# A change to a kernel

A Trainium2 kernel in raw Bass. Each change is traced through the code before it is run; then its result is given, and at the end why.

## The inputs

From the reference program:

~~~python
D_MODEL = 1024
BATCH = 1
SEQ = 1024
DEPTH = 1
N_META = 16
CHUNK = 128
HGRN_HEADS = 4
HGRN_HEAD_DIM = 128
HGRN_WIDTH = HGRN_HEADS * HGRN_HEAD_DIM
CONV_GROUPS = 4
CONV_WIDTH_CH = 512
CONV_K = 3
MIX_WIDTH = HGRN_WIDTH + CONV_WIDTH_CH
IN_PROJ_WIDTH = 4 * HGRN_WIDTH + 3 * CONV_WIDTH_CH
N_EXPERTS = 64
TOP_K = 8
EXPERT_FF = 256
SHARED_FF = 256
ROUTED_SCALE = 2.5
EXPERT_BLOCK = 128
EPS = 1e-6
kernel_name = 'hymba_hgrn2_shortconv_moe'
_drawn_inputs = setup_inputs
def setup_inputs(seed: int = 0) -> dict:
    key = jax.random.key(seed)
    ks = jax.random.split(key, 20)
    nrm = jax.random.normal
    return {
        'x': nrm(ks[0], (BATCH, SEQ, D_MODEL), jnp.float32),
        'meta_tokens': nrm(ks[1], (N_META, D_MODEL), jnp.float32),
        'norm_mix_g': 1.0 + 0.02 * nrm(ks[2], (DEPTH, D_MODEL), jnp.float32),
        'w_in': nrm(ks[3], (DEPTH, D_MODEL, IN_PROJ_WIDTH), jnp.float32) * D_MODEL ** -0.5,
        'lb_table': 0.5 * nrm(ks[4], (DEPTH + 1, HGRN_WIDTH), jnp.float32),
        'hgrn_norm_g': 1.0 + 0.02 * nrm(ks[5], (DEPTH, HGRN_WIDTH), jnp.float32),
        'conv_w': nrm(ks[6], (DEPTH, CONV_K, CONV_WIDTH_CH), jnp.float32) * CONV_K ** -0.5,
        'conv_norm_g': 1.0 + 0.02 * nrm(ks[7], (DEPTH, CONV_WIDTH_CH), jnp.float32),
        'w_out': nrm(ks[8], (DEPTH, MIX_WIDTH, D_MODEL), jnp.float32) * MIX_WIDTH ** -0.5,
        'norm_ffn_g': 1.0 + 0.02 * nrm(ks[9], (DEPTH, D_MODEL), jnp.float32),
        'w_router': nrm(ks[10], (DEPTH, D_MODEL, N_EXPERTS), jnp.float32) * D_MODEL ** -0.5,
        'router_bias': 0.01 * nrm(ks[11], (DEPTH, N_EXPERTS), jnp.float32),
        'w_gate_e': nrm(ks[12], (DEPTH, N_EXPERTS, D_MODEL, EXPERT_FF), jnp.float32) * D_MODEL ** -0.5,
        'w_up_e': nrm(ks[13], (DEPTH, N_EXPERTS, D_MODEL, EXPERT_FF), jnp.float32) * D_MODEL ** -0.5,
        'w_down_e': nrm(ks[14], (DEPTH, N_EXPERTS, EXPERT_FF, D_MODEL), jnp.float32) * EXPERT_FF ** -0.5,
        'w_gate_s': nrm(ks[15], (DEPTH, D_MODEL, SHARED_FF), jnp.float32) * D_MODEL ** -0.5,
        'w_up_s': nrm(ks[16], (DEPTH, D_MODEL, SHARED_FF), jnp.float32) * D_MODEL ** -0.5,
        'w_down_s': nrm(ks[17], (DEPTH, SHARED_FF, D_MODEL), jnp.float32) * SHARED_FF ** -0.5,
        'norm_final_g': 1.0 + 0.02 * nrm(ks[18], (D_MODEL,), jnp.float32),
    }
def setup_inputs(seed=0):
    import zlib
    import numpy as np
    out = dict(_drawn_inputs(seed))
    spreads = {}
    factors = {}
    for name, (base, spread) in spreads.items():
        noise = np.random.default_rng([zlib.crc32(name.encode()), seed]).standard_normal(out[name].shape)
        drawn = base * np.exp(spread * noise) if base else spread * noise
        out[name] = __import__('jax').numpy.asarray(drawn.astype(out[name].dtype))
    for name, factor in factors.items():
        out[name] = (out[name] * factor).astype(out[name].dtype)
    return out
~~~

## The kernel

This version passes the check below. Parts that the changes do not touch are left out, as marked.

~~~python
import concourse.bass as bass
from concourse import mybir
from contextlib import ExitStack
F32 = mybir.dt.float32
F32R = mybir.dt.float32r
I32 = mybir.dt.int32
ALU = mybir.AluOpType
ACT = mybir.ActivationFunctionType
P = 128
D = 1024
KT = D // P
T = 1024
TT = T // P
META = 16
# ... lines 15 to 17 left out
E_N = 64
TOPK = 8
# ... lines 20 to 27 stand in the diff
ROUTED_SCALE = 2.5
COL_Q, COL_F, COL_I, COL_GB, COL_CV = 0, HW, 2 * HW, 3 * HW, 5 * HW
# ... lines 30 to 32 left out
        self.engine, self.sem, self.base, self.k = engine, sem, 0, 0
# ... lines 34 to 39 left out
        self.steps, self.base, self.k = steps, i * steps + self.start, 0
    def leave(self, turns):
        assert self.k == self.steps, (self.k, self.steps)
        self.base, self.k = self.start + turns * self.steps, 0
def bcast(ap, n):
    return ap.rearrange("p (a o) -> p a o", o=1).to_broadcast([ap.shape[0], ap.shape[1], n])
# ... lines 46 to 48 left out
def setup(nc, ctx, ins, K):
    def sb(name, shape, dt=F32):
        return ctx.enter_context(nc.sbuf_tensor(name, shape, dt))
# ... lines 52 to 59 stand in the diff
    K.eps = sb("eps", [P, 1])
    cv = 2 * HEADS * ALL
    K.XHP, K.WQ = shared(nc, (("xT_high", [P, cv]), ("wq_parts", [P, 2, D])))
    K.XH = K.XHP[:, 0:KT * T].rearrange("p (t n) -> p t n", t=KT)
    K.place = sb("place", [P, 2 * 3 * KT * FF])
    K.WR = [[K.place[:, (3 * i + k) * KT * FF:(3 * i + k + 1) * KT * FF] for k in range(3)] for i in range(2)]
def phase_norm(nc, ins, K):
    x = ins["x"].rearrange("b (j p) n -> p (b j) n", p=P)
    with ExitStack() as ctx:
        def sb(name, shape, dt=F32):
            return ctx.enter_context(nc.sbuf_tensor(name, shape, dt))
        xt = sb("xt", [P, TT + 1, D])
# ... lines 72 to 77 left out
        sem = lambda n: ctx.enter_context(nc.semaphore(n))
# ... lines 79 to 104 left out
        def _(pool):
            pool.memset(K.ident[:, :], 0.0).then_inc(s_c0, 1)
# ... lines 107 to 112 left out
        def _(act):
            act.wait_ge(s_c, 3)
            def root(c):
# ... lines 116 to 126 left out
                act.activation(rstd[0:n, j:j + 1], ss[0:n, j:j + 1], ACT.Sqrt, bias=K.eps[0:n, 0:1], scale=1.0 / D).then_inc(s_rt, 1)
            def high(c):
                act.wait_ge(s_ev, c + 1)
                cols = slice((c - 1) * P, c * P)
                act.activation(K.XH[:, :, cols], K.xT[:, :, META + cols.start:META + cols.stop], ACT.Copy).then_inc(s_hi, 1)
            root(0)
            for c, j in enumerate(order):
# ... lines 134 to 139 left out
                act.activation(xs[c % 2][0:n, :], xt[0:n, j, :], ACT.Copy, scale=rstd[0:n, j:j + 1]).then_inc(s_xs, 1)
# ... lines 141 to 144 left out
        def _(dve):
# ... lines 146 to 150 left out
            def low(c):
                dve.wait_ge(s_hi, c)
                cols = slice((c - 1) * P, c * P)
                dve.tensor_tensor(K.XL[:, :, cols], K.xT[:, :, META + cols.start:META + cols.stop],
                                  K.XH[:, :, cols].bitcast(F32), ALU.subtract).then_inc(s_lo, 1)
# ... lines 156 to 172 left out
        def _(pe):
            pe.wait_ge(s_c, 3)
            for c, j in enumerate(order):
# ... lines 176 to 179 left out
                rows = xs[c % 2][0:n, :].rearrange("p (k t) -> p t k", t=KT)
# ... lines 181 to 183 left out
def phase_mix(nc, ctx_out, ins, K):
# ... lines 185 to 188 left out
    K.QO = keep("QO", [P, HEADS, T])
    K.CV = K.place[:, 0:2 * HEADS * ALL].rearrange("p (c t) -> p c t", t=ALL)
    K.ng = keep("ng", [P, 2, HEADS])
    with ExitStack() as ctx:
        def sb(name, shape, dt=F32):
            return ctx.enter_context(nc.sbuf_tensor(name, shape, dt))
        def ps(name, shape):
            return ctx.enter_context(nc.psum_tensor(name, shape, F32))
        sem = lambda n: ctx.enter_context(nc.semaphore(n))
# ... lines 198 to 252 left out
        def _(sp):
# ... lines 254 to 260 left out
            with sp.Fori(0, L1) as i:
                for s, col in ((0, COL_F), (1, COL_Q)):
                    sp.wait_ge(s_wfree[s], i + 1)
                    sp.sem_inc(s_t, 1)
                    sp.dma_start(wbuf[s][:, :, :], w_in[:, :, bass.ds(i * P + col, P)]).then_inc(s_w[s], 16)
            with sp.Fori(0, L2) as i:
                for s, col in ((2, COL_CV), (3, COL_GB)):
                    sp.wait_ge(s_wfree[s], i + 1)
                    sp.sem_inc(s_t, 1)
                    sp.dma_start(wbuf[s][:, :, :], w_in[:, :, bass.ds(i * P + col, P)]).then_inc(s_w[s], 16)
# ... lines 271 to 307 left out
        def _(pe):
# ... lines 309 to 328 left out
            def project(s, b, base):
                cols = slice(512 * b, 512 * b + 512)
# ... lines 331 to 363 left out
            with pe.Fori(0, L2) as i:
# ... lines 365 to 381 left out
                def pieces():
                    for s, blk, k in ((2, 0, 1), (2, 1, 2), (3, 0, 3), (3, 1, 4)):
# ... lines 384 to 386 left out
                        cols = slice(META + 512 * blk, META + 512 * blk + 512)
# ... lines 388 to 434 left out
        def _(act):
            for k in range(NI):
                pair = slice(2 * k, 2 * k + 2)
                act.activation(WI[0][:, pair, :], wi[:, pair, :], ACT.Copy).then_inc(s_wsh, 1)
# ... lines 439 to 461 left out
            def exp_z(n, turn):
                act.wait_ge(s_zz, turn)
                act.activation(EZ[:, :, 0:n], Z[:, :, 0:n], ACT.Exp, scale=-1.0).then_inc(s_ez, 1)
            def log_f(n, turn):
                act.wait_ge(s_fv, turn)
# ... lines 467 to 475 left out
            def turn(i, ahead):
# ... lines 477 to 484 left out
                act.copy(QS[:, :, :], K.QO[:, :, bass.ds(i * P, P)]).then_inc(s_cp, 1)
                act.copy(VC[:, :, :].rearrange("p h v -> p (h v)"), VT[:, bass.ds(i, 1), :]).then_inc(s_cp, 1)
# ... lines 487 to 509 left out
                act.copy(K.QO[:, :, bass.ds(i * P, P)], o_ps[:, :, :]).then_inc(s_oev, 1)
# ... lines 511 to 514 left out
        def _(dve):
            step = Chain(dve, s_d)
            tt, ts, stt = nc.vector.tensor_tensor, nc.vector.tensor_scalar, nc.vector.scalar_tensor_tensor
            for k in range(NI):
                pair = slice(2 * k, 2 * k + 2)
                dve.wait_ge(s_wsh, k + 1)
                tt(WI[1][:, pair, :], wi[:, pair, :], WI[0][:, pair, :].bitcast(F32), ALU.subtract).then_inc(s_wsl, 1)
# ... lines 522 to 524 left out
            tt(lbw[:, 1, :], lbt[:, 1, :], lbw[:, 4, :], ALU.subtract).then_inc(s_lbx, 1)
# ... lines 526 to 533 left out
            def sigmoid(n, turn):
                dve.wait_ge(s_ez, turn)
                step(ts(SG[:, :, 0:n], EZ[:, :, 0:n], 1.0, None, ALU.add))
                step(nc.vector.reciprocal(SG[:, :, 0:n], SG[:, :, 0:n]))
            def gate(n):
                step(tt(FV[:, :, 0:n], SG[:, :, 0:n], bcast(oml, n), ALU.mult))
                step(tt(SG[:, :, 0:n], EZ[:, :, 0:n], SG[:, :, 0:n], ALU.mult))
                tt(FV[:, :, 0:n], FV[:, :, 0:n], bcast(lb, n), ALU.add).then_inc(s_fv, 1)
            def sums(n, turn):
                step(tt(KK[:, :, 0:n], SG[:, :, 0:n], bcast(oml, n), ALU.mult))
                dve.wait_ge(s_lf, turn)
# ... lines 545 to 554 left out
            with dve.Fori(0, L1) as i:
                for s in range(2):
                    dve.wait_ge(s_wsh, i * 2 + (NI + s + 1))
                    dve.sem_inc(s_t, 1)
                    tt(WS[s][1], wbuf[s], WS[s][0].bitcast(F32), ALU.subtract).then_inc(s_wsl, 1)
# ... lines 560 to 580 left out
            def turn(i, ahead):
# ... lines 582 to 587 left out
                def logs(l):
# ... lines 589 to 593 left out
                    tt(d1, b1, ref, ALU.subtract).then_inc(s_dd, 1)
                def factors(l):
# ... lines 596 to 599 left out
                    tt(w1, w1, halves(QS[:, :, :], half)[1], ALU.mult).then_inc(s_ww, 1)
# ... lines 601 to 646 left out
def phase_out(nc, ins, K, h2_d, xn2_d):
# ... lines 648 to 650 left out
    with ExitStack() as ctx:
        def sb(name, shape, dt=F32):
            return ctx.enter_context(nc.sbuf_tensor(name, shape, dt))
        def ps(name, shape):
            return ctx.enter_context(nc.psum_tensor(name, shape, F32))
        sem = lambda n: ctx.enter_context(nc.semaphore(n))
# ... lines 657 to 663 left out
        Y = [sb(f"Y{i}", [P, 2 * HEADS, P]) for i in range(2)]
        SQ = sb("SQ", [P, 2 * HEADS, P])
        RT = [sb(f"RT{i}", [P, 2 * HEADS, P]) for i in range(2)]
# ... lines 667 to 672 left out
        s_wo, s_c, s_z = [sem(f"wo_in{i}") for i in range(2)], sem("gffn_in"), sem("zero_row")
# ... lines 674 to 676 left out
        s_y, s_op, s_h2 = sem("mixed"), sem("out_projected"), sem("residual_added")
# ... lines 678 to 682 left out
        K.wr = tail[:, 0:KT * E_N].rearrange("p (t n) -> p t n", t=KT)
        K.bias = tail[:, KT * E_N:(KT + 1) * E_N]
# ... lines 685 to 687 left out
        def _(sp):
# ... lines 689 to 692 left out
            sp.dma_start(gffn[:, :], ins["norm_ffn_g"].to_broadcast([P, D])).then_inc(s_c, 16)
            sp.dma_start(K.wr, ins["w_router"].rearrange("l (p t) n -> p (l t) n", t=KT)).then_inc(s_w, 16)
            sp.dma_start(K.bias, ins["router_bias"].to_broadcast([P, E_N])).then_inc(s_w, 16)
            sp.wait_ge(s_z, 1)
# ... lines 697 to 710 left out
        def _(pool):
            pool.memset(zrow[:, :], 0.0).then_inc(s_z, 1)
        @block.tensor
        def _(pe):
# ... lines 715 to 722 left out
            def turn(j):
# ... lines 724 to 726 left out
                rows = X2[j % 2][:, :].rearrange("p (k t) -> p t k", t=KT)
# ... lines 728 to 732 left out
            for j in range(TT):
                pe.wait_ge(s_y, j + 1)
# ... lines 735 to 749 left out
        def _(act):
# ... lines 751 to 755 left out
            def roots(j):
                act.wait_ge(s_ms, j + 1)
                if j >= 2:
                    act.wait_ge(s_y, j - 1)
# ... lines 760 to 776 left out
            for j in range(TT):
# ... lines 778 to 785 left out
                act.activation(sh[:, TT + j:TT + j + 1], sh[:, j:j + 1], ACT.Sqrt, bias=K.eps[:, 0:1], scale=1.0 / D).then_inc(s_r2, 1)
# ... lines 787 to 790 left out
        def _(dve):
            step = Chain(dve, s_d)
            tt, stt = nc.vector.tensor_tensor, nc.vector.scalar_tensor_tensor
            for h in range(HEADS):
                dve.wait_ge(s_sig, h + 1)
                stt(G[:, h, :], G[:, h, :], K.ng[:, 0, h:h + 1], sg[h % 2][:, :], ALU.mult, ALU.mult).then_inc(s_gate, 1)
            def mix(j):
# ... lines 798 to 800 left out
                y, R, cols = Y[j % 2], RT[j % 2], slice(j * P, j * P + P)
# ... lines 802 to 805 left out
                tt(y[:, 0:HEADS, :], y[:, 0:HEADS, :], G[:, :, cols], ALU.mult).then_inc(s_y, 1)
            dve.wait_ge(s_gate, HEADS)
            mix(0)
            for j in range(TT):
# ... lines 810 to 813 left out
                for half in range(2):
                    cols = slice(512 * half, 512 * half + 512)
# ... lines 816 to 824 left out
                stt(X2[j % 2][:, :], H[j % 2][:, :], sh[:, TT + j:TT + j + 1], gffn[:, :], ALU.mult, ALU.mult).then_inc(s_x2, 1)
def phase_route(nc, ins, K, h2_d, acc_d, tbl_d):
    with ExitStack() as ctx:
        def sb(name, shape, dt=F32):
            return ctx.enter_context(nc.sbuf_tensor(name, shape, dt))
        def ps(name, shape):
            return ctx.enter_context(nc.psum_tensor(name, shape, F32))
        sem = lambda n: ctx.enter_context(nc.semaphore(n))
# ... lines 833 to 839 left out
        si = sb("si", [P, TT * TOPK], I32)
# ... lines 841 to 843 left out
        before = sb("before", [P, P])
# ... lines 845 to 849 left out
        exrow = sb("exrow", [1, ITEMS])
        twos = sb("twos", [1, 32])
        pr = sb("pr", [1, 1])
        tj = sb("tj", [1, 32])
# ... lines 854 to 859 stand in the diff
        H = [sb(f"HH{i}", [P, D]) for i in range(2)]
        lg, rk, ct = ps("lg", [P, TT, E_N]), ps("rk", [P, TT, E_N]), ps("ct", [P, 512])
        pair = [[ps(f"pair{i}{k}", [P, 512]) for k in range(2)] for i in range(2)]
        tp = ps("tp", [P, 512])
        s_ws, s_wd = sem("shared_in"), sem("shared_down_in")
        s_k0, s_k = sem("patterns_cleared"), sem("patterns_set")
        s_fi, s_fo = sem("table_blank"), sem("table_blank_written")
        s_lg, s_sc, s_mk, s_rk = sem("logits"), sem("sigmoids_r"), sem("chosen"), sem("ranks")
        s_pay, s_sca, s_ti = sem("payload"), sem("table_scattered"), sem("table_in")
        s_tp, s_tk, s_ex, s_er = sem("table_turned"), sem("table_kept"), sem("experts_counted"), sem("experts_row")
        s_gu, s_sg, s_gv, s_hs = sem("gate_up"), sem("sig_shared"), sem("silu_shared"), sem("hidden_shared")
# ... lines 871 to 877 stand in the diff
        accv = acc_d[0:T, :].rearrange("(j p) n -> p j n", p=P)
        tbl_rows = tbl_d.rearrange("(i c) w -> i (c w)", c=CAP)
        tbl_rests = tbl_rows[0:2 * PAIRS, 2 * P:2 * CAP].rearrange("(m q) n -> m q n", q=2)
        @block.sync
        def _(sp):
# ... lines 883 to 885 left out
            for e in range(2):
                for k, src in enumerate(expert_weights(ins)[:3 - e]):
                    sp.dma_start(K.WR[e][k][:, :].rearrange("p (o t f) -> p o t f", o=1, t=src.shape[2]), src[:, e:e + 1, :, :]) \
                        .then_inc(s_pre, 16)
            sp.wait_ge(s_fi, 2)
            sp.dma_start(tbl_rows, fill[:, :, :].rearrange("i c w -> i (c w)")).then_inc(s_fo, 16)
            sp.dma_start(acc_d[T:T + CAP, :], h2_d[T:T + CAP, :]).then_inc(s_ao, 16)
# ... lines 893 to 902 left out
            sp.wait_ge(s_pre, 16 * 5)
            sp.wait_ge(s_sca, 16 * TT * TOPK)
            sp.dma_start(tbl[:, :, :].rearrange("i c w -> i (c w)"), tbl_rows).then_inc(s_ti, 16)
            sp.dma_start(tbr[:, :, :, :].rearrange("m q c w -> m q (c w)"), tbl_rests).then_inc(s_ti, 16)
            sp.wait_ge(s_ti, 32)
        @block.gpsimd
        def _(pool):
            pool.memset(before[:, :], 1.0).then_inc(s_k0, 1)
            pool.memset(fill[:, :, 1:2], 0.0).then_inc(s_fi, 1)
            pool.iota(fill[:, :, 0], [[1, CAP]], base=T, channel_multiplier=0, allow_small_or_imprecise_dtypes=True).then_inc(s_fi, 1)
            pool.memset(zero[:, :], 0.0).then_inc(s_k, 1)
            pool.iota(e0[:, :], [[CAP, E_N]], base=0, channel_multiplier=0, allow_small_or_imprecise_dtypes=True).then_inc(s_k, 1)
            pool.iota(pidx[:, :], [[0, 1]], base=0, channel_multiplier=1, allow_small_or_imprecise_dtypes=True).then_inc(s_k, 1)
            pool.iota(exrow[:, 0:E_N], [[1, E_N]], base=0, channel_multiplier=0, allow_small_or_imprecise_dtypes=True).then_inc(s_k, 1)
            pool.iota(twos[:, :], [[2, 32]], base=0, channel_multiplier=0, allow_small_or_imprecise_dtypes=True).then_inc(s_k, 1)
            pool.iota(pay[:, :, :, 0], [[P, TT], [0, TOPK]], base=0, channel_multiplier=1,
                      allow_small_or_imprecise_dtypes=True).then_inc(s_k, 1)
            pool.wait_ge(s_k0, 1)
            pool.affine_select(out=before[:, :], in_=before[:, :], compare_op=ALU.is_gt, fill=0.0,
                               base=0, pattern=[[1, P]], channel_multiplier=-1).then_inc(s_k, 1)
# ... lines 923 to 930 left out
        def _(pe):
# ... lines 932 to 935 left out
            for b in range(2):
                pe.wait_ge(s_lk, b + 1)
                for j in range(4 * b, 4 * b + 4):
                    last = pe.transpose(lg[:, j, :], LT[:, j * P:j * P + P], K.ident[0:E_N, 0:E_N])
            last.then_inc(s_lg, 1)
            def hidden(b, f):
# ... lines 942 to 944 left out
                for w, out, s in ((wgs, pair[g % 2][0], s_gu), (wus, pair[g % 2][1], s_up)):
                    for t in range(KT):
                        last = pe.matmul(out[:, :], w[:, t, f * P:f * P + P], K.xT[:, t, 512 * b:512 * b + 512],
                                         start=(t == 0), stop=(t == KT - 1))
                    last.then_inc(s, 1)
            pe.wait_ge(s_ws, 32)
            hidden(0, 0)
            pe.wait_ge(s_k, 7)
            pe.wait_ge(s_mk, 1)
            for j in range(TT):
                last = pe.matmul(rk[:, j, :], before[:, :], MK[:, j, :], start=True, stop=(j == 0))
                if j:
                    last = pe.matmul(rk[:, j, :], K.ones[:, :], MS[:, j - 1, :], start=False, stop=True)
            last = pe.matmul(ct[:, 0:E_N], K.ones[:, :], MS[:, TT - 1, :], start=True, stop=True)
# ... lines 959 to 961 left out
            pe.matmul(tp[0:1, 0:ITEMS - E_N], tex[:, 0:1], K.ident[:, 0:ITEMS - E_N], start=True, stop=True).then_inc(s_er, 1)
# ... lines 963 to 965 left out
            for j in range(TT):
# ... lines 967 to 974 left out
                last.then_inc(s_y, 1)
            pe.wait_ge(s_ti, 32)
# ... lines 977 to 984 stand in the diff
            for b in range(2):
# ... lines 986 to 995 left out
        def _(dve):
            step = Chain(dve, s_d)
            tt, ts, stt = nc.vector.tensor_tensor, nc.vector.tensor_scalar, nc.vector.scalar_tensor_tensor
            def shared(g):
                b, f = divmod(g, 2)
                dve.wait_ge(s_sg, g + 1)
                tt(sgs[:, :], sgs[:, :], pair[g % 2][0][:, :], ALU.mult).then_inc(s_gv, 1)
                dve.wait_ge(s_gv, g + 1)
                dve.wait_ge(s_up, g + 1)
# ... lines 1005 to 1010 stand in the diff
            for j in range(TT):
                last = nc.vector.max(m8[:, j, :], BI[:, j, :])
# ... lines 1013 to 1018 left out
            for j in range(1, TT):
                step(tt(MS[:, j, :], MS[:, j - 1, :], MK[:, j, :], ALU.add))
            dve.sem_inc(s_mk, 1)
            step(tt(GT[:, :, :], SC[:, :, :], MK[:, :, :], ALU.mult))
# ... lines 1023 to 1061 left out
            step(ts(tj[:, :], twos[:, :], inc[0:1, E_N - 1:E_N], None, ALU.is_lt))
            step(nc.vector.reduce_sum(pr[:, :], tj[:, :], mybir.AxisListType.X))
            step(ts(pr[:, :], pr[:, :], float(E_N // 2 - 1), None, ALU.add))
# ... lines 1065 to 1068 left out
            for j in range(TT):
                dve.wait_ge(s_y, j + 1)
                dve.wait_ge(s_h[j % 2], 16 * (j // 2 + 1))
                for half in range(2):
# ... lines 1073 to 1083 stand in the diff
            ins["w_down_e"].rearrange("l e (f p) n -> p (l e) f n", p=P))
def phase_experts(nc, ins, K, xn2_d, acc_d):
    weights = expert_weights(ins)
    WR = K.WR
    with ExitStack() as ctx:
        def sb(name, shape, dt=F32):
            return ctx.enter_context(nc.sbuf_tensor(name, shape, dt))
        def ps(name, shape):
            return ctx.enter_context(nc.psum_tensor(name, shape, F32))
        sem = lambda n: ctx.enter_context(nc.semaphore(n))
        two = range(2)
        WH = [sb(f"WH{i}", [P, KT * FF], F32R) for i in two]
        WL = [sb(f"WL{i}", [P, KT * FF], F32R) for i in two]
# ... lines 1097 to 1114 stand in the diff
        s_g, s_gr = [sem(f"gathered{i}") for i in two], sem("rest_gathered")
        s_gt, s_ad, s_free = sem("gates_set"), sem("rows_added"), sem("rows_free")
        s_tm, s_xk = sem("x_turned"), sem("x_kept")
# ... lines 1118 to 1124 stand in the diff
        def pairs(engine):
            return engine.value_load(K.pairs[0:1, 0:1], min_val=E_N // 2 - 1, max_val=LIMIT - 1)
        @block.sync
        def _(sp):
            def load(n, q, matrices):
                e = sp.value_load(K.expert[0:1, bass.ds(n, 1)], min_val=0, max_val=E_N - 1)
                for k in matrices:
                    src = weights[k]
# ... lines 1133 to 1138 stand in the diff
                    sp.dma_start(WR[q][k][:, :].rearrange("p (o t f) -> p o t f", o=1, t=src.shape[2]), src[:, bass.ds(e, 1), :, :]) \
                        .then_inc(s_raw[q][k], 16)
# ... lines 1141 to 1148 stand in the diff
                    load(i * 2 + (q + 3), 1 - q, (0, 1))
                    load(i * 2 + (q + 2), q, (2,))
            for k in two:
                sp.wait_ge(s_raw[0][k], last * 16 + 32)
                sp.sem_inc(turn["sp"], 1)
        @block.gpsimd
        def _(pool):
            def gather(q, n):
                pool.tensor_copy(gi[q][:, :], K.idx[0][:, bass.ds(n, 1)]).then_inc(s_gi, 1)
                pool.wait_ge(s_gi, n + 1)
                pool.sem_inc(turn["pool"], 1)
                pool.indirect_dma_start(XG[q][:, :], None, xn2_d, bass.IndirectOffsetOnAxis(ap=gi[q][:, :], axis=0)) \
                    .then_inc(s_g[q], 16)
            def gather_rest(m):
                pool.tensor_copy(gj[:, :], K.rest[:, bass.ds(m, 1)]).then_inc(s_gj, 1)
                pool.wait_ge(s_gj, m + 1)
                pool.sem_inc(turn["pool"], 1)
                pool.indirect_dma_start(XR[0:2 * CAP1, :], None, xn2_d, bass.IndirectOffsetOnAxis(ap=gj[:, :], axis=0)) \
                    .then_inc(s_gr, 16)
            def gates(n, q):
                for r in two:
# ... lines 1170 to 1189 stand in the diff
                    pool.wait_ge(s_tm, n * 2 + 6)
                    pool.sem_inc(turn["pool"], 1)
                    gather(q, n + 4)
                    if q == 0:
                        pool.wait_ge(s_gr, i * 16 + 32)
                        pool.sem_inc(turn["pool"], 1)
                        pool.wait_ge(s_tr, i + 2)
                        pool.sem_inc(turn["pool"], 1)
                        gather_rest(i + 2)
                add_rows(n, q)
            gather(0, 0)
            pool.memset(XR[:, :], 0.0).then_inc(s_z, 1)
# ... lines 1202 to 1211 stand in the diff
            pool.wait_ge(s_gr, 16)
            pool.wait_ge(s_tr, 1)
            gather_rest(1)
            pool.wait_ge(s_g[1], 16)
# ... lines 1216 to 1222 stand in the diff
                turn_(last, q, 1 - q)
            for q in two:
                pool.wait_ge(s_g[q], last * 16 + 32)
# ... lines 1226 to 1234 stand in the diff
                    last = pe.transpose(xp[t // 4][:, t % 4, :], rows[:, t, :], K.ident[:, :])
                    if t % 4 == 3:
                        last.then_inc(s_tm, 1)
            def rest_turned():
                rows = XR[:, :].rearrange("p (k t) -> p t k", t=KT)
                for t in range(KT):
                    last = pe.transpose(xp[t // 4][:, t % 4, :], rows[:, t, :], K.ident[:, :])
                last.then_inc(s_tr, 1)
            def gate_up(q, n, f, loads):
                if n is not None:
                    pe.wait_ge(s_gk, n * 2 + (f - 1))
                for k in two:
                    if f == 0:
                        pe.wait_ge(s_raw[q][k], loads * 16)
                    raw = WR[q][k][:, :].rearrange("p (t f) -> p t f", t=KT)
# ... lines 1250 to 1268 stand in the diff
                if ahead >= 1:
                    pe.wait_ge(s_xk, n * 2 + 4)
                    pe.wait_ge(s_rk, i * 2 + (2 * q + 2))
                    gate_up(1 - q, n + 1, 0, i + (q + 1))
                if ahead >= 2:
                    pe.wait_ge(s_g[q], i * 16 + 32)
                    turned(q)
                if ahead >= 1:
                    gate_up(1 - q, n + 1, 1, None)
                if ahead >= 2 and q == 0:
# ... lines 1279 to 1285 stand in the diff
            pe.wait_ge(s_gr, 16)
            pe.wait_ge(s_xk, 2)
            rest_turned()
            pe.wait_ge(s_rk, 2)
            gate_up(0, None, 0, 1)
# ... lines 1291 to 1298 stand in the diff
                    turn_(i, q, 2)
            for q in two:
                turn_(last, q, 1 - q)
# ... lines 1302 to 1311 stand in the diff
                act.copy(XS[:, q, 4 * h:4 * h + 4, 0:P], xp[h][:, :, :]).then_inc(s_xk, 1)
            def keep_rest(h, m):
                act.wait_ge(s_tr, m + 1)
                act.copy(XS[:, :, 4 * h:4 * h + 4, P:CAP],
                         xp[h][:, :, 0:2 * CAP1].rearrange("p t (q s) -> p q t s", q=2)).then_inc(s_rk, 1)
# ... lines 1317 to 1346 stand in the diff
            keep_rest(0, 0)
            keep_rest(1, 0)
# ... lines 1349 to 1355 stand in the diff
                for q in two:
                    turn_(i, q, 2)
            for q in two:
                turn_(last, q, 1 - q)
        @block.vector
        def _(dve):
            step = Chain(dve, s_hc)
            tt = nc.vector.tensor_tensor
            def low_down(q, n):
                dve.wait_ge(s_dhi, n + 1)
                tt(WL[q][:, :], WR[q][2][:, :], WH[q][:, :].bitcast(F32), ALU.subtract).then_inc(s_dlo, 1)
# ... lines 1367 to 1386 stand in the diff
                step.enter(i, 12)
# ... lines 1388 to 1394 stand in the diff
            return ctx.enter_context(nc.sbuf_tensor(name, shape, dt))
        sem = lambda n: ctx.enter_context(nc.semaphore(n))
        A = [sb(f"A{j}", [P, D]) for j in range(TT)]
        junk = [sb(f"junkf{i}", [P, D]) for i in range(2)]
        ss, rt = sb("ssf", [P, TT]), sb("rtf", [P, TT])
        gf = sb("gf", [P, D])
# ... lines 1401 to 1403 left out
        accv = acc_d[0:T, :].rearrange("(j p) n -> p j n", p=P)
        outv = out.rearrange("b (j p) n -> p (b j) n", p=P)
        @block.sync
        def _(sp):
            for j in range(TT):
# ... lines 1409 to 1411 left out
                if j == 0:
                    sp.dma_start(gf[:, :], ins["norm_final_g"].rearrange("(o n) -> o n", o=1).to_broadcast([P, D])).then_inc(s_gf, 16)
# ... lines 1414 to 1418 left out
        def _(act):
            for j in range(TT):
# ... lines 1421 to 1425 left out
                act.activation(rt[:, j:j + 1], ss[:, j:j + 1], ACT.Sqrt, bias=K.eps[:, 0:1], scale=1.0 / D).then_inc(s_r, 1)
        @block.vector
        def _(dve):
            dve.wait_ge(s_gf, 16)
            for j in range(TT):
# ... lines 1431 to 1433 left out
                nc.vector.scalar_tensor_tensor(A[j][:, :], A[j][:, :], rt[:, j:j + 1], gf[:, :], ALU.mult, ALU.mult).then_inc(s_o, 1)
def build(nc, ins, out):
    h2_d = nc.dram_tensor("h2_rows", (T + CAP, D), F32, kind="Internal").ap()
    xn2_d = nc.dram_tensor("xn2_rows", (T + CAP, D), F32, kind="Internal").ap()
    acc_d = nc.dram_tensor("acc_rows", (T + CAP, D), F32, kind="Internal").ap()
# ... lines 1439 to 1441 left out
    K = Kept()
# ... lines 1443 to 1473 left out
~~~

## The check

Each version is built for the chip and then run in the instruction-level simulator with its race detector on. The run must end, and the outputs must be finite and agree with the reference within bounds. A version can fail by a data race, a semaphore race, a deadlock, NaN or inf, wrong values, a read of memory that it has not written, or a refusal by the build. The simulator fills memory that was never written with NaN and refuses most reads of bytes that still belong to an earlier tile. The race detector takes semaphore waits and drains, with what follows from them, as order. Queue order serves between TensorE's matmuls and transposes, except in the row-tile case below; on another engine it does not order a compute instruction's write after an earlier compute instruction's read, whatever the distance. It also counts as data races, when nothing orders them, two engines on one PSUM bank and 32-partition quadrant, reads included; two matmuls from different row tiles of one tiling mode into one bank and quadrant; and two Pool instructions in which different Q7 cores both read or both write the same 16 partitions, the cores being counted from each operand's start partition. A wait on an engine's compute instruction covers its earlier compute instructions. Most reads of SBUF or PSUM bytes last written under another tensor's name are refused, padding included.

## Change 1, to the kernel above

~~~diff
--- before.py
+++ after.py
@@ -20,8 +20,10 @@
 FF = 256
 EPS = 1e-6
 LEVELS = [64, 32, 16, 8, 4, 2, 1]
-CAP = 168
+CAP = 160
 CAP1 = CAP - P
+QUARTERS = P // CAP1
+DQ = D // QUARTERS
 ITEMS = E_N + (T * TOPK) // CAP + 3
 PAIRS = ITEMS // 2
 MORE = -(-T // CAP) - 1
@@ -52,8 +54,8 @@
     K.ident = sb("ident", [P, P])
     K.ones = sb("ones", [P, P])
     K.tab = sb("tables", [P, 4 * ITEMS + PAIRS])
-    K.idx = [K.tab[0:n, k * ITEMS:(k + 1) * ITEMS].bitcast(I32) for k, n in enumerate((P, CAP1))]
-    K.gate = [K.tab[0:n, (2 + k) * ITEMS:(3 + k) * ITEMS] for k, n in enumerate((P, CAP1))]
+    K.idx = [K.tab[:, k * ITEMS:(k + 1) * ITEMS].bitcast(I32) for k in range(2)]
+    K.gate = [K.tab[:, (2 + k) * ITEMS:(3 + k) * ITEMS] for k in range(2)]
     K.rest = K.tab[0:2 * CAP1, 4 * ITEMS:4 * ITEMS + PAIRS].bitcast(I32)
     K.expert = sb("expert", [1, ITEMS], I32)
     K.pairs = sb("pairs", [1, 1], I32)
@@ -854,6 +856,8 @@
         fill = sb("fill", [ITEMS, CAP, 2])
         tbl = sb("tbl", [ITEMS, CAP, 2])
         tbr = sb("tbr", [PAIRS, 2, CAP1, 2])
+        tbx = sb("tbx", [ITEMS, 2, QUARTERS, CAP1])
+        quarter = sb("quarter", [P, 1])
         hs = sb("hs", [P, 2, T])
         LT = sb("LT", [E_N, T])
         sgs = sb("sgs", [P, 512])
@@ -871,7 +875,7 @@
         s_y, s_a, s_ao = sem("shared_out"), sem("acc_tile"), sem("acc_written")
         s_h = [sem(f"h2_in{i}") for i in range(2)]
         s_d = sem("dve_steps3")
-        s_pre = sem("first_weights_in")
+        s_pre, s_tx = sem("first_weights_in"), sem("rest_repeated")
         s_up, s_lt, s_lk = sem("up_done"), sem("logits_by_expert"), sem("logits_kept")
         block = ctx.enter_context(nc.Block())
         h2v = h2_d[0:T, :].rearrange("(j p) n -> p j n", p=P)
@@ -977,8 +981,12 @@
             pe.wait_ge(s_tk, 1)
             pe.transpose(ct[0:2 * CAP1, P:P + PAIRS], tbr[:, :, :, 0].rearrange("m q c -> m (q c)"), K.ident[0:PAIRS, 0:PAIRS])
             for k in range(2):
-                pe.transpose(tp[0:P, k * ITEMS:(k + 1) * ITEMS], tbl[:, 0:P, k], K.ident[0:ITEMS, 0:ITEMS])
-                last = pe.transpose(tp[0:CAP1, (2 + k) * ITEMS:(3 + k) * ITEMS], tbl[:, P:CAP, k], K.ident[0:ITEMS, 0:ITEMS])
+                last = pe.transpose(tp[:, k * ITEMS:(k + 1) * ITEMS], tbl[:, 0:P, k], K.ident[0:ITEMS, 0:ITEMS])
+            last.then_inc(s_tp, 1)
+            pe.wait_ge(s_tx, 2)
+            for k in range(2):
+                last = pe.transpose(ct[:, 2 * P + k * ITEMS:2 * P + (k + 1) * ITEMS], tbx[:, k, :, :].rearrange("i a c -> i (a c)"),
+                                    K.ident[0:ITEMS, 0:ITEMS])
             last.then_inc(s_tp, 1)
         @block.scalar
         def _(act):
@@ -1005,6 +1013,8 @@
                 tt(hs[:, f, 512 * b:512 * b + 512], sgs[:, :], pair[g % 2][1][:, :], ALU.mult).then_inc(s_hs, 1)
             def over_tiles(v):
                 return v[:, :].rearrange("p (o e) -> p o e", o=1).to_broadcast([P, TT, E_N])
+            for j in range(QUARTERS):
+                step(nc.vector.memset(quarter[j * CAP1:(j + 1) * CAP1, :], float(j)))
             dve.wait_ge(s_k, 7)
             dve.wait_ge(s_sc, 1)
             step(tt(BI[:, :, :], SC[:, :, :], over_tiles(bias), ALU.add))
@@ -1073,11 +1083,17 @@
                     cols = slice(512 * half, 512 * half + 512)
                     last = tt(H[j % 2][:, cols], H[j % 2][:, cols], pair[j % 2][half][:, :], ALU.add)
                 last.then_inc(s_a, 1)
+            dve.wait_ge(s_ti, 32)
+            for k in range(2):
+                nc.vector.tensor_copy(tbx[:, k, :, :], tbl[:, P:CAP, k].rearrange("i (o c) -> i o c", o=1)
+                                      .to_broadcast([ITEMS, QUARTERS, CAP1])).then_inc(s_tx, 1)
             dve.wait_ge(s_tp, 1)
+            nc.vector.tensor_copy(K.idx[0][:, :], tp[:, 0:ITEMS])
+            nc.vector.tensor_copy(K.gate[0][:, :], tp[:, ITEMS:2 * ITEMS])
+            dve.wait_ge(s_tp, 2)
             nc.vector.tensor_copy(K.rest[:, :], ct[0:2 * CAP1, P:P + PAIRS])
-            for k, n in ((0, P), (1, CAP1)):
-                nc.vector.tensor_copy(K.idx[k][:, :], tp[0:n, 2 * k * ITEMS:(2 * k + 1) * ITEMS])
-                step(nc.vector.tensor_copy(K.gate[k][:, :], tp[0:n, (2 * k + 1) * ITEMS:(2 * k + 2) * ITEMS]))
+            ts(K.idx[1][:, :], ct[:, 2 * P:2 * P + ITEMS], float(QUARTERS), quarter[:, 0:1], ALU.mult, ALU.add)
+            step(nc.vector.tensor_copy(K.gate[1][:, :], ct[:, 2 * P + ITEMS:2 * P + 2 * ITEMS]))
 def expert_weights(ins):
     return (ins["w_gate_e"].rearrange("l e (p t) f -> p (l e) t f", t=KT),
             ins["w_up_e"].rearrange("l e (p t) f -> p (l e) t f", t=KT),
@@ -1097,18 +1113,21 @@
         XG = [sb(f"XG{i}", [P, D]) for i in two]
         XR = sb("XR", [P, D])
         XS = sb("XS", [P, 2, KT, CAP])
-        SS, HF = (sb(n, [P, 2, CAP]) for n in ("SS", "HF"))
-        HH = [sb(f"hidh{i}", [P, 2, 2 * P], F32R) for i in two]
-        HL = [sb(f"hidr{i}", [P, 2, 2 * P], F32R) for i in two]
+        SS = sb("SS", [P, 2, CAP])
+        HF = [sb(f"HF{i}", [P, 2, CAP]) for i in two]
+        HH = [sb(f"hidh{i}", [P, 2, P], F32R) for i in two]
+        HL = [sb(f"hidr{i}", [P, 2, P], F32R) for i in two]
         YE = [sb(f"YE{i}", [P, D]) for i in two]
-        YF = sb("YF", [CAP1, D])
+        YF = [sb(f"YF{i}", [P, DQ]) for i in two]
         gi = [sb(f"gi{i}", [P, 1], I32) for i in two]
         gj = sb("gj", [2 * CAP1, 1], I32)
-        si = [(sb(f"sia{i}", [P, 1], I32), sb(f"sib{i}", [CAP1, 1], I32)) for i in two]
-        gt = [(sb(f"gta{i}", [P, 1]), sb(f"gtb{i}", [CAP1, 1])) for i in two]
+        si = [(sb(f"sia{i}", [P, 1], I32), sb(f"sib{i}", [P, 1], I32)) for i in two]
+        gt = [(sb(f"gta{i}", [P, 1]), sb(f"gtb{i}", [P, 1])) for i in two]
+        acc_q = acc_d.rearrange("r (j n) -> (r j) n", j=QUARTERS)
         gu = [ps(f"gu{f}", [P, 2, CAP]) for f in two]
         xp = [ps(f"xp{i}", [P, 4, P]) for i in two]
         yp = [ps(f"ype{h}", [P, 512]) for h in two]
+        yr = ps("yrest", [P, DQ])
         s_raw = [[sem(f"weights_in{i}{k}") for k in range(3)] for i in two]
         s_dhi, s_dlo = sem("down_high"), sem("down_low")
         s_gi, s_gj, s_si = sem("gather_index"), sem("rest_index"), sem("scatter_index")
@@ -1118,7 +1137,7 @@
         s_tr, s_rk = sem("rest_turned"), sem("rest_kept")
         s_gu, s_gk = sem("gate_up_done"), sem("gate_up_used")
         s_ss, s_he, s_hc, s_z = sem("sig_e"), sem("hidden_e"), sem("hidden_steps"), sem("pads_zeroed")
-        s_y, s_ya = sem("y_done"), sem("y_kept")
+        s_y, s_ya, s_yr, s_yk = sem("y_done"), sem("y_kept"), sem("rest_done"), sem("rest_stored")
         turn = {e: sem(f"turn_{e}") for e in ("sp", "pool")}
         block = ctx.enter_context(nc.Block())
         LIMIT = ITEMS // 2 - 1
@@ -1133,6 +1152,8 @@
                     if k == 2 and not isinstance(n, int):
                         sp.wait_ge(s_dlo, n - 1)
                         sp.sem_inc(turn["sp"], 1)
+                        sp.wait_ge(s_yr, n - 1)
+                        sp.sem_inc(turn["sp"], 1)
                     elif k == 0:
                         sp.wait_ge(s_gu, n * 2 - 2)
                         sp.sem_inc(turn["sp"], 1)
@@ -1141,8 +1162,9 @@
             for q in two:
                 for k in two:
                     sp.sem_inc(s_raw[q][k], 16)
+            sp.sem_inc(s_raw[0][2], 16)
+            load(1, 1, (2,))
             load(2, 0, (0, 1))
-            load(1, 1, (2,))
             last = pairs(sp)
             with sp.Fori(0, last) as i:
                 for q in two:
@@ -1170,20 +1192,25 @@
                     last = pool.tensor_copy(gt[q][r][:, :], K.gate[r][:, bass.ds(n, 1)])
                 last.then_inc(s_gt, 1)
             def add_rows(n, q):
+                if not isinstance(n, int) or n > 0:
+                    pool.wait_ge(s_ad, n * 32)
+                    pool.sem_inc(s_free, 1)
                 for r in two:
                     pool.tensor_copy(si[q][r][:, :], K.idx[r][:, bass.ds(n, 1)]).then_inc(s_si, 1)
                 pool.wait_ge(s_si, n * 2 + 2)
                 pool.sem_inc(turn["pool"], 1)
-                for r, rows in ((0, YE[q]), (1, YF)):
-                    pool.wait_ge(s_ya, n * 4 + (4, 6)[r])
-                    pool.sem_inc(turn["pool"], 1)
-                    pool.indirect_dma_start(acc_d, bass.IndirectOffsetOnAxis(ap=si[q][r][:, :], axis=0), rows[:, :], None,
-                                            compute_op=ALU.add).then_inc(s_ad, 16)
-                pool.wait_ge(s_ad, n * 32 + 32)
-                pool.sem_inc(s_free, 1)
+                pool.wait_ge(s_yk, n + 2)
+                pool.sem_inc(turn["pool"], 1)
+                pool.indirect_dma_start(acc_q, bass.IndirectOffsetOnAxis(ap=si[q][1][:, :], axis=0), YF[q][:, :], None,
+                                        compute_op=ALU.add).then_inc(s_ad, 16)
+                pool.wait_ge(s_ya, n * 2 + 4)
+                pool.sem_inc(turn["pool"], 1)
+                pool.indirect_dma_start(acc_d, bass.IndirectOffsetOnAxis(ap=si[q][0][:, :], axis=0), YE[q][:, :], None,
+                                        compute_op=ALU.add).then_inc(s_ad, 16)
             def turn_(i, q, ahead):
                 n = i * 2 + q
-                gates(n, q)
+                if ahead >= 1:
+                    gates(n + 1, 1 - q)
                 if ahead >= 2:
                     pool.wait_ge(s_g[q], i * 16 + 32)
                     pool.sem_inc(turn["pool"], 1)
@@ -1202,10 +1229,8 @@
             pool.wait_ge(s_z, 1)
             gather_rest(0)
             gather(1, 1)
-            for q in two:
-                for part in (HH, HL):
-                    pool.memset(part[q][:, :, CAP:].bitcast(F32), 0.0).then_inc(s_z, 1)
             pool.sem_inc(s_free, 2)
+            gates(0, 0)
             pool.wait_ge(s_g[0], 16)
             pool.wait_ge(s_tm, 2)
             gather(0, 2)
@@ -1216,7 +1241,9 @@
             pool.wait_ge(s_tm, 4)
             gather(1, 3)
             last = pairs(pool)
-            with pool.Fori(0, last) as i:
+            for q in two:
+                turn_(0, q, 2)
+            with pool.Fori(1, last) as i:
                 for q in two:
                     turn_(i, q, 2)
             for q in two:
@@ -1226,9 +1253,11 @@
                 pool.sem_inc(turn["pool"], 1)
             pool.wait_ge(s_gr, last * 16 + 32)
             pool.sem_inc(turn["pool"], 1)
+            pool.wait_ge(s_ad, last * 64 + 64)
+            pool.sem_inc(turn["pool"], 1)
         @block.tensor
         def _(pe):
-            pe.sem_inc(s_y, 1)
+            pe.sem_inc(s_y, 3)
             def turned(q):
                 rows = XG[q][:, :].rearrange("p (k t) -> p t k", t=KT)
                 for t in range(KT):
@@ -1250,19 +1279,25 @@
                     for t in range(KT):
                         last = pe.matmul(gu[f][:, k, :], raw[:, t, f * P:f * P + P], XS[:, q, t, :], start=(t == 0), stop=(t == KT - 1))
                 last.then_inc(s_gu, 1)
+            def down_rest(q, n):
+                pe.wait_ge(s_yk, n + 1)
+                pe.wait_ge(s_dlo, n + 1)
+                pe.wait_ge(s_he, n * 2 + 2)
+                raw = WR[q][2][:, :].rearrange("p (f n) -> p f n", f=2)
+                for f in two:
+                    for j in range(QUARTERS):
+                        last = pe.matmul(yr[j * CAP1:(j + 1) * CAP1, :], HF[q][:, f, P:CAP], raw[:, f, j * DQ:(j + 1) * DQ],
+                                         start=(f == 0), stop=(f == 1), tile_position=(0, j * CAP1))
+                last.then_inc(s_yr, 1)
             def down(q, n, g):
-                r, half = divmod(g, 2)
-                pe.wait_ge(s_ya, n * 4 + (g + 1))
-                if g == 0:
-                    pe.wait_ge(s_dlo, n + 1)
-                    pe.wait_ge(s_he, n * 2 + 2)
+                pe.wait_ge(s_ya, n * 2 + (g + 1))
                 high, low = (W[q][:, :].rearrange("p (f n) -> p f n", f=2) for W in (WH, WL))
-                rows, cols = slice(r * P, r * P + P), slice(512 * half, 512 * half + 512)
+                cols = slice(512 * g, 512 * g + 512)
                 for f in two:
-                    hh, hl = HH[q][:, f, rows], HL[q][:, f, rows]
-                    pe.matmul(yp[g % 2][:, :], hh, high[:, f, cols], start=(f == 0), stop=False)
-                    pe.matmul(yp[g % 2][:, :], hh, low[:, f, cols], start=False, stop=False)
-                    last = pe.matmul(yp[g % 2][:, :], hl, high[:, f, cols], start=False, stop=(f == 1))
+                    hh, hl = HH[q][:, f, :], HL[q][:, f, :]
+                    pe.matmul(yp[g][:, :], hh, high[:, f, cols], start=(f == 0), stop=False)
+                    pe.matmul(yp[g][:, :], hh, low[:, f, cols], start=False, stop=False)
+                    last = pe.matmul(yp[g][:, :], hl, high[:, f, cols], start=False, stop=(f == 1))
                 last.then_inc(s_y, 1)
             def turn_(i, q, ahead):
                 n = i * 2 + q
@@ -1279,7 +1314,8 @@
                     pe.wait_ge(s_gr, i * 16 + 32)
                     pe.wait_ge(s_xk, n * 2 + 6)
                     rest_turned()
-                for g in range(4):
+                down_rest(q, n)
+                for g in two:
                     down(q, n, g)
             pe.wait_ge(s_g[0], 16)
             turned(0)
@@ -1291,8 +1327,6 @@
             pe.wait_ge(s_g[1], 16)
             turned(1)
             gate_up(0, None, 1, None)
-            pe.wait_ge(s_z, 5)
-            pe.wait_ge(s_ya, 2)
             last = pairs(pe)
             with pe.Fori(0, last) as i:
                 for q in two:
@@ -1302,10 +1336,10 @@
         @block.scalar
         def _(act):
             act.sem_inc(s_ya, 2)
+            act.sem_inc(s_yk, 1)
             def high_down(q, n, loads):
-                if not isinstance(n, int):
-                    act.wait_ge(s_y, n * 4 - 3)
-                    act.wait_ge(s_raw[q][2], loads * 16)
+                act.wait_ge(s_y, n * 2 + 1)
+                act.wait_ge(s_raw[q][2], loads * 16)
                 act.activation(WH[q][:, :], WR[q][2][:, :], ACT.Copy).then_inc(s_dhi, 1)
             def keep(h, q, n):
                 act.wait_ge(s_tm, n * 2 + (h + 1))
@@ -1317,30 +1351,29 @@
             def sigmoid(f, n):
                 act.wait_ge(s_gu, n * 2 + (f + 1))
                 act.activation(SS[:, f, :], gu[f][:, 0, :], ACT.Sigmoid).then_inc(s_ss, 1)
+            def evict_rest(q, n):
+                act.wait_ge(s_gt, n + 1)
+                act.wait_ge(s_free, n + 1)
+                act.wait_ge(s_yr, n + 1)
+                act.activation(YF[q][:, :], yr[:, :], ACT.Copy, scale=gt[q][1][:, 0:1]).then_inc(s_yk, 1)
             def evict(q, n, g):
-                r, half = divmod(g, 2)
-                if g == 0:
-                    act.wait_ge(s_gt, n + 1)
-                    act.wait_ge(s_free, n + 1)
-                if g == 2:
-                    act.wait_ge(s_free, n + 2)
-                act.wait_ge(s_y, n * 4 + (g + 2))
-                out = (YE[q], YF)[r][:, 512 * half:512 * half + 512]
-                act.activation(out, yp[g % 2][0:(P, CAP1)[r], :], ACT.Copy, scale=gt[q][r][:, 0:1]).then_inc(s_ya, 1)
+                act.wait_ge(s_y, n * 2 + (g + 4))
+                act.activation(YE[q][:, 512 * g:512 * g + 512], yp[g][:, :], ACT.Copy, scale=gt[q][0][:, 0:1]).then_inc(s_ya, 1)
             def turn_(i, q, ahead):
                 n = i * 2 + q
+                high_down(q, n, i + 1)
                 if ahead >= 1:
                     sigmoid(0, n + 1)
                 if ahead >= 2:
                     keep(0, q, n + 2)
                     keep(1, q, n + 2)
                 if ahead >= 1:
-                    high_down(1 - q, n + 1, i + 1)
                     sigmoid(1, n + 1)
                 if ahead >= 2 and q == 0:
                     keep_rest(0, i + 1)
                     keep_rest(1, i + 1)
-                for g in range(4):
+                evict_rest(q, n)
+                for g in two:
                     evict(q, n, g)
             keep(0, 0, 0)
             keep(1, 0, 0)
@@ -1349,7 +1382,6 @@
             sigmoid(0, 0)
             keep(0, 1, 1)
             keep(1, 1, 1)
-            high_down(0, 0, None)
             sigmoid(1, 0)
             last = pairs(act)
             with act.Fori(0, last) as i:
@@ -1367,20 +1399,19 @@
             def hidden(f, q, n):
                 dve.wait_ge(s_ss, n * 2 + f + 1)
                 step(tt(SS[:, f, :], SS[:, f, :], gu[f][:, 0, :], ALU.mult))
-                step(tt(HF[:, f, :], SS[:, f, :], gu[f][:, 1, :], ALU.mult))
+                if f == 0:
+                    dve.wait_ge(s_y, n * 2 + 1)
+                step(tt(HF[q][:, f, :], SS[:, f, :], gu[f][:, 1, :], ALU.mult))
                 dve.sem_inc(s_gk, 1)
-                if f == 0 and not isinstance(n, int):
-                    dve.wait_ge(s_y, n * 4 - 3)
-                step(nc.vector.tensor_copy(HH[q][:, f, 0:CAP], HF[:, f, :]))
-                tt(HL[q][:, f, 0:CAP], HF[:, f, :], HH[q][:, f, 0:CAP].bitcast(F32), ALU.subtract).then_inc(s_he, 1)
+                step(nc.vector.tensor_copy(HH[q][:, f, :], HF[q][:, f, 0:P]))
+                tt(HL[q][:, f, :], HF[q][:, f, 0:P], HH[q][:, f, :].bitcast(F32), ALU.subtract).then_inc(s_he, 1)
             def turn_(i, q, ahead):
                 n, o = i * 2 + q, 1 - q
+                low_down(q, n)
                 if ahead >= 1:
                     hidden(0, o, n + 1)
-                    low_down(o, n + 1)
                     hidden(1, o, n + 1)
             hidden(0, 0, 0)
-            low_down(0, 0)
             hidden(1, 0, 0)
             last = pairs(dve)
             with dve.Fori(0, last) as i:
@@ -1388,7 +1419,8 @@
                 for q in two:
                     turn_(i, q, 2)
             step.leave(last)
-            turn_(last, 0, 1)
+            for q in two:
+                turn_(last, q, 1 - q)
 def phase_final(nc, ins, K, acc_d, out):
     with ExitStack() as ctx:
         def sb(name, shape, dt=F32):
~~~

### Trace

**1. The diff in order.**
- Constants: CAP 160, CAP1 32, QUARTERS 4, DQ 256. This gives ITEMS = 64 + 51 + 3 = 118, PAIRS 59 and MORE 6.
- `K.idx`/`K.gate`: both halves are now 128 partitions.
- Route: new `tbx`, `quarter`, `s_tx`. Two transposes go to `tp` and two more to `ct` columns 256..491.
- Experts buffers: `HF`, `YF` doubled, `HH`/`HL` 128 columns, `acc_q`, PSUM `yr`, semaphores `s_yr`, `s_yk`.
- SP: a wait on `s_yr`, an increment of `s_raw[0][2]`, two loads swapped.
- Pool: `gates` one item ahead, `add_rows` waits at its head, first pair peeled, final wait on `s_ad`.
- PE: `down_rest` in four column tiles, `down` for two halves, `s_y` starts at 3.
- ACT: `high_down` at the head of the turn, `evict_rest`. DVE: `low_down` at the head, `s_y` wait inside `hidden`.

**2. Do the sizes fit?** `tbl_rows[0:2 * PAIRS]` is 118 rows, all of ITEMS. `tp` uses 236 columns. `ct` uses 128..186 and 256..491, below 512. At most 51 extra items arise, so `pairs` is at most 31 + 26 = 57 = LIMIT - 1. Then `gather(q, n + 4)` reaches 117 and `gather_rest(i + 2)` reaches 58, both inside. Experts SBUF shrinks: HH/HL lose 4096 bytes, YF loses 2048, HF gains 1216. Route gains under 1 KiB, and its total cannot be formed from the printed lines. Experts PSUM holds seven tensors of at most 2 KiB each, so seven banks of eight if each takes its own.

**3. Are the quarter indices right?** `tbx[:, k, :, :]` repeats the 32 rest entries four times, flattened `(a c)`. After the transpose, partition 32a+c holds entry c. `quarter[j * CAP1:...]` holds j there, so `K.idx[1]` is row*4+j, which matches `acc_d.rearrange("r (j n) -> (r j) n")`. The maximum is 1183*4+3 = 4735 of 4736 rows. The values are exact in fp32. The memsets start at 0, 32, 64, 96. The `ts` takes one PSUM tensor and one pointer scalar, with a 4-byte SBUF output. The memsets are chained by `step`.

**4. Route order.** DVE waits `s_ti` 32 before reading `tbl`, then increments `s_tx` twice, and only then waits `s_tp` 1. PE raises `s_tp` before it waits `s_tx` 2, so there is no cycle. While DVE reads `tp`, PE writes `ct`, another bank. DVE touches `ct` again only after `s_tp` 2. `K.rest` was moved behind that wait too, which avoids a collision on `ct`.

**5. Is column tiling legal, and do its groups destroy each other?** `down_rest` writes `yr[j * CAP1:(j + 1) * CAP1, :]` with `tile_position=(0, j * CAP1)`. The Trainium skill's TensorE page requires the tile column to equal the output's start partition; 0, 32, 64, 96 match. The stationary operand is 128x32, the moving one 128x256, both fp32. The f loop is outside, so four groups are open in one bank. By the skill's PSUM page the zero region is bank x quadrant, and each group has its own quadrant. f=1 therefore adds to f=0. All four have row tile 0, so different row tiles do not meet.

**6. Operands of `down_rest`.** `s_he` n*2+2 covers both halves of `HF[q]`, because each `HL` instruction follows them. `s_dlo` n+1 follows `s_dhi`, which follows `s_raw[q][2]`. For item 0 that is the added `sp.sem_inc(s_raw[0][2], 16)`, its weights coming from the route phase. Item 1 waits 16 from `load(1, 1, (2,))`, and item 2 waits 32. These counts agree.

**7. Can `WR[q][2]` be overwritten early?** `load(n, q, (2,))` waits `s_dlo` n-1 and `s_yr` n-1, which finish item n-2 on DVE and PE. For n=2 both need 1.

**8. Counts of `s_y`.** It starts at 3, with two per item. `high_down(n)` waits 2n+1: values 1 and 3 are already there, and item 2 waits 5, after item 0's last matmul. `WH` is safe, and `WL` through `s_dhi`. `evict` waits 2n+4 and 2n+5, that is 3+2n plus one or two. `hidden(0, ...)` waits 2n+1 before writing `HF[q]`, so item n-2's `down_rest`, issued before its `down`, is also finished. `HH`/`HL` follow. All 128 columns are written, so the removed padding memsets and `s_z` 5 are not needed; `XR` keeps its own `s_z` 1.

**9. Counts of `s_ya` and `s_yk`.** `down` waits 2n+1 and 2n+2, which is bank g of item n-1 evicted. `down_rest` waits `s_yk` n+1, which is item n-1's `yr` read. Pool waits n+2 and 2n+4: item n complete.

**10. Is `gt[1-q]` rewritten under ACT?** `gates(n + 1, 1 - q)` in turn n follows `add_rows(n-1)`, which waited `s_ya` 2n+2. That includes every read of item n-1's gates. `gates(0, 0)` supplies item 0, and the last turn makes none.

**11. `YE`, `YF`, `si` reuse.** `s_free` is 2 at first, and `add_rows(n)`, n>=1, raises it to 2+n after `s_ad` n*32. `evict_rest(n)` waits n+1: items up to n-2 have landed. For n=2 it needs 3, from `add_rows(1)` after 32. `si[q]` is rewritten after `s_ad` n*32 as well. The peeled pair makes n=0 skip the wait without losing a count.

**12. Do the two accumulating DMAs of an item collide?** No `s_ad` wait lies between them. An item's real slots are distinct tokens of one expert, and its blank slots are T+slot, distinct too. Rest quarters therefore touch other rows than `YE`. Between items, `s_ad` n*32 orders everything. The end waits last*64+64 = 32 x (2*last+2), so the phase closes after the last add.

**13. Deadlock, turn 0.** ACT `high_down` needs `s_y` 1 and `s_raw` 16, both preset; DVE gives `s_dlo` 1. PE `gate_up` for item 1 needs `s_gk` 1 and 2, from `hidden` of item 0. ACT sigmoid follows, and DVE `hidden(0, 1, 1)` waits `s_y` 3, preset. PE then has `s_yk` 1, `s_dlo` 1, `s_he` 2.

**14. Deadlock, middle and last turns.** In a middle turn n, `hidden` of n+1 needs item n-1's `down`, already behind PE. SP's `load(n)` needs `s_yr` n-1, also behind. Pool reaches `add_rows(n-1)`, needed by `evict_rest(n)`, after `s_tm` 2n+4, which PE gives in turn n-1. In the last turns ACT and DVE both run q=1 now, so `s_dhi`/`s_dlo` reach 2*last+2.

**15. DVE chain count.** Each `hidden` still has three `step` calls, four per trip: 12, as in `step.enter(i, 12)`. `low_down` has none.

**16. Weighing.** No fault was found. The riskiest new access is the four-quadrant fp32 write to `yr` beside the reuse of `HF` and `WR[q][2]`. It is closed by the matching `tile_position`, the `s_y` wait in `hidden` and the `s_yr` wait in SP. The remaining doubt lies in the builder's acceptance of the tiled fp32 matmul and the unseen route space. The forecast is that the version passes.

Verdict before the run: it passes the check (chance of passing: 77 in 100).

### Result

The version passed the check. It also gave the right result on a Trainium2 chip.

## Why change 1 passed

A near version failed with a data race:

~~~text
RaceCondition: Serialization hazard (Pool instruction with Q7 core 2 writing SBUF partitions 32-47 then Pool instruction with Q7 core 0 writing SBUF partitions 32-47): the earlier instruction is Pool instruction #119 and engine Pool is only synchronized with Pool instructions through #116 when the current instruction issues; two Q7 cores both reading, or both writing, the same 16 SBUF partitions at the same time can corrupt data and hang the Pool engine (seen on trn2 hardware). Make the Pool engine wait for the earlier instruction's completion before it issues the current one.
Earlier instruction:
[cut]
~~~

From that version to this one (the hunks that bear on the fault; 11 others are left out):

~~~diff
--- before.py
+++ after.py
@@ -915,6 +915,4 @@
             pool.memset(fill[:, :, 1:2], 0.0).then_inc(s_fi, 1)
             pool.iota(fill[:, :, 0], [[1, CAP]], base=T, channel_multiplier=0, allow_small_or_imprecise_dtypes=True).then_inc(s_fi, 1)
-            for j in range(QUARTERS):
-                pool.memset(quarter[j * CAP1:(j + 1) * CAP1, :], float(j)).then_inc(s_k, 1)
             pool.memset(zero[:, :], 0.0).then_inc(s_k, 1)
             pool.iota(e0[:, :], [[CAP, E_N]], base=0, channel_multiplier=0, allow_small_or_imprecise_dtypes=True).then_inc(s_k, 1)
@@ -956,5 +954,5 @@
             pe.wait_ge(s_ws, 32)
             hidden(0, 0)
-            pe.wait_ge(s_k, 7 + QUARTERS)
+            pe.wait_ge(s_k, 7)
             pe.wait_ge(s_mk, 1)
             for j in range(TT):
@@ -1016,5 +1014,7 @@
             def over_tiles(v):
                 return v[:, :].rearrange("p (o e) -> p o e", o=1).to_broadcast([P, TT, E_N])
-            dve.wait_ge(s_k, 7 + QUARTERS)
+            for j in range(QUARTERS):
+                step(nc.vector.memset(quarter[j * CAP1:(j + 1) * CAP1, :], float(j)))
+            dve.wait_ge(s_k, 7)
             dve.wait_ge(s_sc, 1)
             step(tt(BI[:, :, :], SC[:, :, :], over_tiles(bias), ALU.add))
~~~

The easiest place to break was filling `quarter`, which needs writes starting at partitions 0, 32, 64 and 96. The near version did this on Pool with `pool.memset(quarter[j * CAP1:(j + 1) * CAP1, :], float(j))`, among start-0 instructions and with no wait between them. Q7 cores are counted from the operand's start partition, so a start-0 writer serves partitions 32-47 with core 2, while the j = 1 memset serves them with core 0.

The message states the deciding rule: two Q7 cores writing the same 16 partitions need a completion wait between them, and Pool was synchronized only through #116 while the earlier instruction was #119. The later instruction is likely the j = 1 memset. The earlier one is likely a start-0 `fill` write, since the j = 0 memset covers only partitions 0-31; its text is cut.

This version writes `step(nc.vector.memset(quarter[j * CAP1:(j + 1) * CAP1, :], float(j)))` on the Vector engine, which has no Q7 cores. `step` also precedes the pointer-scalar read. The Pool increments go away, and both waits return to `s_k` 7. The printed new Pool copies, into `si` and `gt`, start at partition 0.

Beside these Vector memsets, the new quadrant-offset writes are TensorE's, into `yr`, with `tile_position=(0, j * CAP1)` matching each output start.

The trace in hindsight. The forecast was right. Steps 3, 5, 8, 9 and 11 carry it, through the quarter indices, the column tiles and the `s_y`, `s_ya`, `s_yk` and `s_free` counts. Step 3 lists starts "0, 32, 64, 96" and the chaining, but never asks which engine writes them. That placement is what the near run shows to matter, so the riskiest choice was passed over. Step 2 left the route total open because lines are left out, and it assumed one bank per PSUM tensor. The pass settles the doubts of step 16: the build accepts the tiled fp32 matmul, and the space suffices. The chip run gave the right result as well.

To carry over. When a change fills a buffer by partition blocks with different start partitions, check which engine does it: on Pool, writes with different start partitions that cover the same partitions (here a start-0 write and a block at 32) can put different Q7 cores on the same 16 partitions and then need a completion wait, which the Vector engine's memsets do not need for that reason.
